# A change to a kernel

A Trainium2 kernel in raw Bass. Each change is traced through the code before it is run; then its result is given, and at the end why.

## The inputs

From the reference program:

~~~python
D_MODEL = 1024
BATCH = 1
SEQ = 1024
DEPTH = 2
GRID_W = 64
CTX_LEN = 256
N_MIXERS = 4
N_A = (DEPTH + 3) // N_MIXERS
N_B = (DEPTH + 2) // N_MIXERS
N_C = (DEPTH + 1) // N_MIXERS
N_D = DEPTH // N_MIXERS
EPS = 1e-6
ROPE_THETA = 10000.0
Q_BLOCK = 128
D_RNN = 1280
RG_BLOCKS = 8
RG_BW = D_RNN // RG_BLOCKS
RG_CONV = 4
RG_CONV_LEFT = 2
RG_C = 8.0
NA_HEADS = 16
NA_DH = D_MODEL // NA_HEADS
NA_KR = 8
NA_KC = 16
GQA_HEADS = 16
GQA_KV = 4
GQA_GROUP = GQA_HEADS // GQA_KV
GQA_DH = D_MODEL // GQA_HEADS
DIFF_HEADS = 8
DIFF_DH = D_MODEL // (2 * DIFF_HEADS)
D_FF = 2816
FFN_CONV = 3
kernel_name = 'hybrid_interleaved_diffusion_trunk'
_drawn_inputs = setup_inputs
def setup_inputs(seed: int = 0) -> dict:
    key = jax.random.key(seed)
    ks = iter(jax.random.split(key, 40))
    f32 = jnp.float32
    D = D_MODEL
    def nrm(shape, scale):
        return jax.random.normal(next(ks), shape, f32) * scale
    def gain(shape):
        return 1.0 + nrm(shape, 0.05)
    u = jax.random.uniform(next(ks), (N_A, 2, D_RNN), f32, 0.9, 0.999)
    return {
        'x': nrm((BATCH, SEQ, D), 1.0),
        'c': nrm((BATCH, D), 1.0),
        'ctx': nrm((BATCH, CTX_LEN, D), 1.0),
        'c_ctx': nrm((D,), 1.0),
        'mod_w': nrm((DEPTH, D, 6 * D), 0.5 * D ** -0.5),
        'mod_b': nrm((DEPTH, 6 * D), 0.02),
        'norm1_g': gain((DEPTH, D)),
        'norm2_g': gain((DEPTH, D)),
        'rg_w_in': nrm((N_A, D, 2 * D_RNN), D ** -0.5),
        'rg_conv_w': nrm((N_A, RG_CONV, D_RNN), RG_CONV ** -0.5),
        'rg_conv_b': nrm((N_A, D_RNN), 0.02),
        'rg_wa': nrm((N_A, 2, RG_BLOCKS, RG_BW, RG_BW), RG_BW ** -0.5),
        'rg_ba': nrm((N_A, 2, D_RNN), 0.02),
        'rg_wx': nrm((N_A, 2, RG_BLOCKS, RG_BW, RG_BW), RG_BW ** -0.5),
        'rg_bx': nrm((N_A, 2, D_RNN), 0.02),
        'rg_lam': jnp.log(u) - jnp.log1p(-u),
        'rg_w_out': nrm((N_A, D_RNN, D), D_RNN ** -0.5),
        'na_w_in': nrm((N_B, D, 3 * D), D ** -0.5),
        'na_rpb': nrm((N_B, NA_HEADS, 2 * NA_KR - 1, 2 * NA_KC - 1), 0.1),
        'na_w_out': nrm((N_B, D, D), D ** -0.5),
        'gqa_w_in': nrm((N_C, D, (GQA_HEADS + 2 * GQA_KV) * GQA_DH), D ** -0.5),
        'gqa_q_norm': gain((N_C, GQA_DH)),
        'gqa_k_norm': gain((N_C, GQA_DH)),
        'gqa_w_out': nrm((N_C, GQA_HEADS * GQA_DH, D), (GQA_HEADS * GQA_DH) ** -0.5),
        'diff_w_in': nrm((N_D, D, 3 * D), D ** -0.5),
        'diff_lq1': nrm((N_D, DIFF_DH), 0.1),
        'diff_lk1': nrm((N_D, DIFF_DH), 0.1),
        'diff_lq2': nrm((N_D, DIFF_DH), 0.1),
        'diff_lk2': nrm((N_D, DIFF_DH), 0.1),
        'diff_subln_g': gain((N_D, 2 * DIFF_DH)),
        'diff_w_out': nrm((N_D, D, D), D ** -0.5),
        'ffn_w_up': nrm((DEPTH, D, 2 * D_FF), D ** -0.5),
        'ffn_conv_w': nrm((DEPTH, FFN_CONV, 2 * D_FF), FFN_CONV ** -0.5),
        'ffn_conv_b': nrm((DEPTH, 2 * D_FF), 0.02),
        'ffn_w_down': nrm((DEPTH, D_FF, D), D_FF ** -0.5),
        'final_g': gain((D,)),
    }
def setup_inputs(seed=0):
    import zlib
    import numpy as np
    out = dict(_drawn_inputs(seed))
    spreads = {}
    factors = {'norm2_g': 2.751,
     'rg_conv_b': 2.989,
     'rg_ba': 31.759,
     'rg_bx': 8.0,
     'na_rpb': 41.196,
     'ffn_conv_b': 7.325}
    for name, (base, spread) in spreads.items():
        noise = np.random.default_rng([zlib.crc32(name.encode()), seed]).standard_normal(out[name].shape)
        drawn = base * np.exp(spread * noise) if base else spread * noise
        out[name] = jnp.asarray(drawn.astype(out[name].dtype))
    for name, factor in factors.items():
        out[name] = (out[name] * factor).astype(out[name].dtype)
    return out
~~~

## The kernel

This version passes the check below. Parts that the changes do not touch are left out, as marked.

~~~python
from contextlib import ExitStack
import concourse.bass as bass
from concourse import mybir
F32 = mybir.dt.float32
F32R = mybir.dt.float32r
ALU = mybir.AluOpType
ACT = mybir.ActivationFunctionType
AX_X = mybir.AxisListType.X
ds = bass.ds
P = 128
D = 1024
SEQ = 1024
CTX = 256
# ... lines 14 to 23 left out
DH = 64
# ... lines 25 to 27 left out
QC = 16
NCB = GW // QC
KC = 32
KC_AT = [min(max(QC * b - NA_KC // 2, 0), GW - KC) for b in range(NCB)]
QR = P // QC
NCH = 5
EPS = 1e-6
MASKED = -1.0e30
BANK = 512
# ... lines 37 to 65 left out
    def __init__(self, eng, sem, base=0):
        self.eng, self.sem, self.base, self.n = eng, sem, base, 0
# ... lines 68 to 74 left out
    def put(self, name, shape, dt=F32):
        n = 4
        for s in shape[1:]:
            n *= s
        t = self.nc.alloc_sbuf_tensor_at(name, shape, dt, offset=self.at)
        self.at += (n + 31) // 32 * 32
        return t
    def same_place(self):
        return Plan(self.nc, self.at)
def build(nc, t, out):
# ... lines 85 to 89 left out
    def sem(name):
        phase_sems.append(nc.alloc_semaphore(name))
        return phase_sems[-1]
# ... lines 93 to 97 left out
    m.sem = sem
# ... lines 99 to 104 left out
    m.ident = pl.put("ident", [P, P])
# ... lines 106 to 123 left out
    m.oT = [Plan(nc, ring_at + (2 + FIRST_PLACE[0]) % 3 * D * 4).put("oT0", [P, SEQ])]
    span = 3 * D * 4
    far = span - KR * P * 4
    m.oraw = [Plan(nc, ring_at + far * i).put(f"oraw{i}", [P, KR, P]) for i in range(2)]
    m.oH = [Plan(nc, ring_at + span + far * i).put(f"oH{i}", [P, KR, P], F32R) for i in range(2)]
    m.oL = [Plan(nc, ring_at + 2 * span + far * i).put(f"oL{i}", [P, KR, P], F32R) for i in range(2)]
    z_at = pl.at
    m.zH = pl.put("zH", [P, KD, TOK], F32R)
    m.zLraw = Plan(nc, pl.at).put("zLraw", [P, KD, TOK])
    m.zL = pl.put("zL", [P, KD, TOK], F32R)
    zp = Plan(nc, z_at)
    m.xraw = zp.put("xraw", [P, TOK // P, D])
    m.vraw = Plan(nc, ring_at + 2 * D * 4).put("vraw", [P, VT, P])
    m.masked = Plan(nc, ring_at + span + 2 * D * 4).put("masked", [P, (2 * NA_KR - 1) * KC])
    zp = Plan(nc, z_at)
    m.outT = zp.put("outT", [P, SEQ // P, D])
    arena = pl.at
    a = Plan(nc, arena)
    m.res = a.put("res", [P, KD, TOK])
    w = a.same_place()
    wp = a.same_place()
    m.rstd1 = wp.put("rstd1", [P, TOK])
    wp = [wp, wp, wp, Plan(nc, ring_at + span), Plan(nc, ring_at + 2 * span)]
    m.modring = [p.put(f"modring{i}", [P, MODG]) for i, p in enumerate(wp)]
    m.sq = w.put("sq", [P, 2, TOK])
    m.ztmp_p = Plan(nc, a.at).put("ztmp_p", [P, 2, BANK])
    tp = Plan(nc, a.at)
    m.sq_t = tp.put("sq_t", [P, 3, BANK])
    m.ztmp_t = tp.put("ztmp_t", [P, 2, BANK])
    w = a.same_place()
    m.G = w.put("G", [P, TOK])
    m.V = w.put("V", [P, TOK])
    m.hH = w.put("hH", [P, 2, TOK], F32R)
    m.hL = w.put("hL", [P, 2, TOK], F32R)
    m.acc = w.put("acc", [P, TOK])
    m.diag_p = w.put("diag_p", [P, BANK // P, P])
    w = Plan(nc, arena)
    m.qH, m.qL, m.kH, m.kL = [], [], [], []
    for i in range(2):
        if i == 1:
            m.vstage = w.same_place().put("vstage", [P, 8, BANK])
        m.qH.append(w.put(f"qH{i}", [P, SEQ], F32R))
        m.qL.append(w.put(f"qL{i}", [P, SEQ], F32R))
# ... lines 167 to 173 stand in the diff
    w = Plan(nc, arena)
    m.xH = w.put("xH", [P, TOK], F32R)
    m.x = Plan(nc, w.at).put("x", [P, TOK])
    m.xL = w.put("xL", [P, TOK], F32R)
    m.xrH = w.put("xrH", [P, TOK], F32R)
    m.xr = Plan(nc, w.at).put("xr", [P, TOK])
    m.xrL = w.put("xrL", [P, TOK], F32R)
    m.A2 = Plan(nc, w.at).put("A2", [P, TOK])
    m.xS = w.put("xS", [P, TOK], F32R)
    m.GG = w.put("GG", [P, TOK])
    m.A = w.put("A", [P, TOK])
    m.RT = [None, None, None, w.put("RT3", [P, TOK])]
    m.RT[0] = w.put("RT0", [P, TOK])
    m.RT[1] = w.put("RT1", [P, TOK])
    t_at = w.at
    m.T = w.put("T", [P, 4, TOK])
    m.RT[2] = w.put("RT2", [P, TOK])
    m.GG2 = Plan(nc, arena).put("GG2", [P, TOK])
    m.A3 = m.x
    wp = Plan(nc, arena + 2 * TOK * 4)
    m.o1H = wp.put("o1H", [P, KR, P], F32R)
    m.o1L = wp.put("o1L", [P, KR, P], F32R)
    m.o1raw = Plan(nc, modring_at).put("o1raw", [P, KR, P])
    wp = Plan(nc, t_at)
    m.yH9, m.yL8, m.yL9, m.yH8 = [wp.put(n, [P, TOK], F32R) for n in ("yH9", "yL8", "yL9", "yH8")]
    w.at = max(w.at, arena + (KD + 2) * TOK * 4 + 4 * 13 * P * 4)
    m.modrow = w.put("modrow", [P, BANK])
    sm = Plan(nc, nc.sbuf_usable_end // 32 * 32 - 64)
    m.rowstat = sm.put("rowstat", [P, 2, 8])
    m.ps = es.enter_context(nc.psum_tensor("ps", [P, 8 * BANK], F32))
    with es:
        run(setup)
        run(front)
        run(back)
def front(nc, m):
    norm2, norm1 = Pieces(nc, m, "n01", 0, 1, TOK, m.ztmp_p), Pieces(nc, m, "n10", 1, 0, TOK, m.ztmp_t)
    att = attention(nc, m, norm1)
    up = ffn(nc, m, 0, TOK, norm2, norm1, att)
    pr = rg_out(nc, m, norm2, up)
    rg = rglru(nc, m, pr)
# ... lines 214 to 249 left out
def mod_turn(nc, m):
    for b in range(4):
        last = nc.tensor.transpose(m.ps[:, MISC + b * P:MISC + (b + 1) * P], m.modrow[:, b * P:(b + 1) * P], m.ident[:, :])
# ... lines 253 to 269 left out
def setup(nc, m):
    t, sem, ps = m.t, m.sem, m.ps
    NT = TOK // P
    x_in = [sem(f"su_x_in{i}") for i in range(NT)]
# ... lines 274 to 298 left out
    def channels(name, a):
        out = []
        for k in range(a.shape[0]):
            for h in range(2):
# ... lines 303 to 309 left out
                out.append((m.vraw[at % P:at % P + 1, at // P, :].rearrange("a (b c) -> a b c", c=RB), half[:, P:RG_BW].unsqueeze(0)))
# ... lines 311 to 318 left out
    with nc.Block() as block:
        @block.sync
        def _(sp):
            for dst, a in first_dmas:
                sp.dma_start(dst, a).then_inc(first_in, 16)
            for i in range(NT):
# ... lines 325 to 337 left out
        def _(gp):
            mo = Order(gp, const)
            mo(nc.gpsimd.memset(m.ident[:, :], 0.0))
            mo(nc.gpsimd.affine_select(out=m.ident[:, :], in_=m.ident[:, :], compare_op=ALU.not_equal, fill=1.0, base=0,
# ... lines 342 to 358 left out
        def _(pe):
# ... lines 360 to 365 left out
            nc.tensor.transpose(ps[:, MISC:MISC + P], m.vraw[:, 0, :], m.ident[:, :]).then_inc(vec_T, 1)
            for i in range(NT):
# ... lines 368 to 370 left out
                for f in range(KD):
                    ins = nc.tensor.transpose(ps[:, x_bank(i) + f * P:x_bank(i) + f * P + P], m.xraw[:, i, f * P:(f + 1) * P], m.ident[:, :])
# ... lines 373 to 386 left out
            for i in range(1, VT):
                n = min(P, N_VEC - i * P)
                ins = nc.tensor.transpose(ps[:, VEC_BANK + (i - 1) * P:VEC_BANK + (i - 1) * P + n], m.vraw[0:n, i, :], m.ident[0:n, 0:n])
# ... lines 390 to 394 left out
        def _(act):
# ... lines 396 to 398 left out
            nc.scalar.activation(m.vec[:, 0:P], ps[:, MISC:MISC + P], ACT.Copy).then_inc(vec_ready, 1)
# ... lines 400 to 402 left out
            for i in range(NT):
                act.wait_ge(x_in[i], 16)
                nc.scalar.activation(m.zLraw[:, :, :].rearrange("p k n -> p (k n)")[:, i * D:(i + 1) * D], m.xraw[:, i, :], ACT.Square, accum_out=m.root[:, i:i + 1]).then_inc(summed, 1)
            act.wait_ge(summed, NT)
            act.wait_ge(const, 4)
            nc.scalar.activation(m.root[:, :], m.root[:, :], ACT.Sqrt, bias=m.eps[:, :], scale=1.0 / D).then_inc(rooted, 1)
# ... lines 409 to 411 left out
            ao(nc.scalar.activation(m.lru[:, 0, :], m.lru[:, 0, :], ACT.Exp, scale=-1.0))
# ... lines 413 to 415 left out
            nc.scalar.activation(m.lru[:, 3, :], m.lru[:, 2, :], ACT.Tanh, scale=0.5).then_inc(act_ln, 1)
            for i, (c, n) in enumerate(chunks(TOK)):
                act.wait_ge(spread, i + 1)
                nc.scalar.activation(m.rstd1[:, c:c + n], ps[:, RSTD_BANK + c:RSTD_BANK + c + n], ACT.Copy).then_inc(rstd_ready, 1)
            act.wait_ge(w_in_raw, 16 * HALF)
            act.wait_ge(mod_used, KD - 3)
            for n in range(2):
                nc.scalar.activation(m.wH[:, n, :], m.wraw[:, n, :], ACT.Copy).then_inc(w_high, 1)
            act.wait_ge(vec_T, 2)
            nc.scalar.activation(m.vec[:, P:N_VEC], ps[:, VEC_BANK:VEC_BANK + N_VEC - P], ACT.Copy).then_inc(vec_ready, 1)
        @block.vector
        def _(dve):
# ... lines 428 to 432 left out
            for i in range(NT):
                copy(i)
            dve.wait_ge(rooted, 1)
            nc.vector.reciprocal(m.root[:, :], m.root[:, :]).then_inc(inverted, 1)
            dve.wait_ge(inverted, 1)
            nc.vector.tensor_tensor(m.diag[:, :, :], m.ident[:, :].unsqueeze(1).to_broadcast([P, NT, P]),
                                    m.root[:, :].unsqueeze(2).to_broadcast([P, NT, P]), ALU.mult).then_inc(diagonal, 1)
# ... lines 440 to 442 left out
            dve.wait_ge(res_ready, NT)
# ... lines 444 to 460 left out
def lru_constants(nc, m, dve, vo, a_order, lru_ready, act_ln):
# ... lines 462 to 465 left out
    vo(nc.vector.reciprocal(r[4], r[4]))
    vo(nc.vector.scalar_tensor_tensor(out=r[3], in0=r[3], scalar=2.0, in1=r[4], op0=ALU.mult, op1=ALU.mult))
    vo(nc.vector.tensor_tensor(r[3], r[3], r[0], ALU.subtract))
    vo(nc.vector.reciprocal(r[1], r[1]))
# ... lines 470 to 477 left out
class Pieces:
    BANKS = (7, 6, 5)
    def __init__(self, nc, m, tag, l, which, ntok, ztmp):
# ... lines 481 to 485 left out
        self.scaled, self.high, self.low = [m.sem(f"{tag}_{n}") for n in ("scaled", "high", "low")]
# ... lines 487 to 496 left out
    def sums(self, pe, c, sq, squares, adds):
# ... lines 498 to 506 left out
    def root(self, act, c):
# ... lines 508 to 510 left out
        self.nc.scalar.activation(self.m.root[:, at // P:(at + n) // P], self.m.ps[:, b:b + n // P], ACT.Sqrt,
                                  bias=self.m.eps[:, :], scale=1.0 / D).then_inc(self.rooted, 1)
    def inverse(self, dve, c):
# ... lines 514 to 517 left out
        nc.vector.reciprocal(root, root).then_inc(self.inverted, 1)
# ... lines 519 to 521 left out
        nc.vector.tensor_tensor(m.diag_p[:, 0:n // P, :], m.ident[:, :].unsqueeze(1).to_broadcast([P, n // P, P]),
                                root.unsqueeze(2).to_broadcast([P, n // P, P]), ALU.mult).then_inc(self.diagonal, 1)
# ... lines 524 to 532 left out
    def place(self, q):
        c, k = divmod(q, KD)
        at, n = self.pieces[c]
        return c, k, at, n, 0 if at < SEQ else 1
    def z_high(self, act, q):
        m = self.m
        c, k, at, n, s = self.place(q)
        act.wait_ge(self.scaled, q + 1)
        self.nc.scalar.activation(m.zH[:, k, at:at + n], self.ztmp[:, q % 2, 0:n], ACT.Identity,
                                  bias=m.mod[:, self.l, s, self.shift + k:self.shift + k + 1]).then_inc(self.high, 1)
    def z(self, dve, q):
        nc, m = self.nc, self.m
        if q < self.n * KD:
# ... lines 546 to 549 left out
            nc.vector.scalar_tensor_tensor(out=self.ztmp[:, q % 2, 0:n], in0=m.res[:, k, at:at + n], scalar=m.gain[:, self.l, self.which, s, k:k + 1],
                                           in1=self.rstd(c), op0=ALU.mult, op1=ALU.mult).then_inc(self.scaled, 1)
# ... lines 552 to 578 left out
def rglru(nc, m, nxt):
    t, sem, ps = m.t, m.sem, m.ps
# ... lines 581 to 603 left out
    for h in range(2):
        for b in range(NB):
# ... lines 606 to 608 left out
            elif h == 0:
# ... lines 610 to 614 left out
    for kind, h, j in units:
        if kind in "xg":
            blocks.append((kind, h, j))
        elif kind == GATES[0]:
# ... lines 619 to 678 left out
    def gpsimd(gp):
# ... lines 680 to 685 left out
        def stack(h, b):
# ... lines 687 to 689 left out
            elif h > 0:
# ... lines 691 to 693 left out
        def whole(h, b):
# ... lines 695 to 697 left out
            elif tile(h, b) > 0:
# ... lines 699 to 704 left out
        def bias_rows(n):
            for q in range(8 * n, 8 * n + 8):
                first = min(max(q - NA_KC // 2, 0), GW - NA_KC)
                at = first - KC_AT[q // QC]
# ... lines 709 to 796 left out
    def place(q):
        c, k = divmod(q, KD)
# ... lines 799 to 804 left out
    def z_mid(act, q):
        z, gain, shift = z_terms(q)
        nc.scalar.activation(z, z, ACT.Identity, scale=gain, bias=shift).then_inc(z_mid_act, 1)
# ... lines 808 to 815 left out
    def z_high_part(act, q):
# ... lines 817 to 826 left out
        nc.scalar.activation(m.zH[:, k, at:at + n], z, ACT.Copy).then_inc(z_high, 1)
# ... lines 828 to 836 left out
    def scalar(act):
        def split(n):
# ... lines 839 to 844 left out
            if kind in "xg":
                nc.scalar.activation(m.wH[:, n % 3, :], m.wraw[:, n % 3, :], ACT.Copy).then_inc(w_high, 1)
            else:
                rows = P if kind == "main" else 3 * RB
                nc.scalar.activation(m.wH[0:rows, n % 3, 0:4 * RG_BW], m.wraw[0:rows, n % 3, 0:4 * RG_BW], ACT.Copy).then_inc(w_high, 1)
        def conv(h, j):
# ... lines 851 to 853 left out
            elif tile(h, j) > 0 and j < REM:
# ... lines 855 to 858 left out
            nc.scalar.activation(xbuf(j), src_of(("x", h, j)), ACT.Identity, scale=vcol(m, "rg_conv_w", 2 * KR + i),
                                 bias=vcol(m, "rg_conv_b", i)).then_inc(x_mid, 1)
            split(B[("x", h, j)] + 3)
        def high(h, j):
            act.wait_ge(x_conv, xn(h, j) + 1)
            nc.scalar.activation(xhigh(j), xbuf(j), ACT.Copy).then_inc(x_high, 1)
# ... lines 865 to 874 left out
        def gates(h, b):
            prior = (h, b - 1) if b > 0 else (h - 1, NB - 1)
            for n, kind in enumerate(GATES):
# ... lines 878 to 883 left out
                nc.scalar.activation(m.T[:, i, :], src_of((kind, h, b)), ACT.Tanh, scale=0.5,
# ... lines 885 to 887 left out
        def rest(h, b):
# ... lines 889 to 894 left out
            for i, kind in enumerate(KINDS):
                nc.scalar.activation(m.RT[i][rows, :], src[RB * i:RB * i + RB, :], ACT.Tanh, scale=0.5,
# ... lines 897 to 903 left out
        def decays(h, b, d):
# ... lines 905 to 915 left out
            nc.scalar.activation(a, tr, ACT.Exp, scale=lrucol(m, 2, i), bias=lrucol(m, 2, i)).then_inc(a_ready, 1)
        def squares(h, b, d):
# ... lines 918 to 921 left out
            nc.scalar.activation(tr, tr, ACT.Tanh, scale=lrucol(m, 0, i), bias=lrucol(m, 0, i)).then_inc(t2_ready, 1)
# ... lines 923 to 927 left out
        def last_high(j):
            act.wait_ge(y_product, 1 if j < REM else 2)
            act.wait_ge(scans, chain_at(1, NB - 1, 1) + 1 if j < REM else chain_at(1, REM, 0) + 1)
            nc.scalar.activation(m.yH8[:, :] if j < REM else m.yH9[:, :], gate_out(1, j), ACT.Copy).then_inc(y_high, 1)
# ... lines 932 to 946 left out
        for h in range(2):
            for b in range(NB):
# ... lines 949 to 951 left out
                rest(h, b)
# ... lines 953 to 962 left out
                elif h == 0:
# ... lines 964 to 994 left out
    def vector(dve):
        to = Order(dve, taps_order)
        do = Order(dve, dir_order)
        def split(n):
# ... lines 999 to 1005 left out
            elif kind == "main":
# ... lines 1007 to 1085 left out
        for h in range(2):
            for b in range(NB):
# ... lines 1088 to 1103 left out
                elif h == 0:
# ... lines 1105 to 1122 left out
                else:
                    nxt.w_low(dve, 1)
                    nxt.w_low(dve, 0)
# ... lines 1126 to 1130 left out
                    nxt.w_low(dve, 2)
# ... lines 1132 to 1163 left out
def rg_out(nc, m, norm, nxt):
    sem, ps = m.sem, m.ps
# ... lines 1166 to 1236 left out
    def w_high_of(act, mt):
# ... lines 1238 to 1241 left out
        elif mt == 1:
            act.wait_ge(rg.unit_done, rg.last_units[0] + 1)
            act.wait_ge(rg.whole_x, KR)
        elif mt == 2:
# ... lines 1246 to 1248 left out
        nc.scalar.activation(oH(mt), oraw(mt), ACT.Copy).then_inc(w_high, 1)
# ... lines 1250 to 1252 left out
    def high(act, k):
        act.wait_ge(y_in[k], 16)
        nc.scalar.activation(yH(k), m.zLraw[:, k, :], ACT.Copy).then_inc(y_high, 1)
# ... lines 1256 to 1296 left out
    def tensor(pe):
# ... lines 1298 to 1337 left out
        for c, (at, n) in enumerate(norm.pieces):
            for k in range(K):
                if c == 1 and k == 4:
                    norm.sums(pe, 0, last_sq(0), LAST + 1, LAST + 1)
                if c == 2 and k == 7:
                    norm.sums(pe, 1, last_sq(1), LAST + 2, LAST + 1)
# ... lines 1344 to 1386 left out
    part.w_high, part.w_low, part.high, part.low = w_high_of, w_low_of, high, low
    part.sync, part.scalar, part.gpsimd, part.tensor, part.vector = sync, scalar, gpsimd, tensor, vector
    return part
def project(nc, m, l, w, K, ntok, norm, nxt):
    sem, ps = m.sem, m.ps
# ... lines 1392 to 1428 left out
    def scalar(act):
        def high(mt):
# ... lines 1431 to 1433 left out
            nc.scalar.activation(m.oH[mt % 2][:, 0:K, :], m.oraw[mt % 2][:, 0:K, :], ACT.Copy).then_inc(w_high, 1)
# ... lines 1435 to 1445 left out
        for k in range(K):
# ... lines 1447 to 1449 left out
            nc.scalar.activation(yH(k)[:, 0:ntok], yraw(k), ACT.Copy).then_inc(y_high, 1)
# ... lines 1451 to 1471 left out
    def tensor(pe):
# ... lines 1473 to 1493 left out
        for c, (at, n) in enumerate(norm.pieces):
            for k in range(K):
                if c == 1 and k == 4:
                    norm.sums(pe, 0, last_sq(0), LAST + 1, LAST + 1)
                if c == 2 and k == 7:
                    norm.sums(pe, 1, last_sq(1), LAST + 2, LAST + 1)
# ... lines 1500 to 1503 left out
    def vector(dve):
        def w_low(mt):
            s = mt % 2
            dve.wait_ge(w_high, mt + 1)
            nc.vector.tensor_tensor(m.oL[s][:, 0:K, :], m.oraw[s][:, 0:K, :], m.oH[s][:, 0:K, :].bitcast(F32), ALU.subtract).then_inc(w_ready, 1)
# ... lines 1509 to 1526 left out
        w_low(0)
        for k in range(K):
            if k == 4:
                w_low(1)
            dve.wait_ge(y_high, k + 1)
            nc.vector.tensor_tensor(yL(k)[:, 0:ntok], yraw(k), yH(k)[:, 0:ntok].bitcast(F32), ALU.subtract).then_inc(y_ready, 1)
        for mt in range(KD - 2):
            add(mt)
            w_low(mt + 2)
# ... lines 1536 to 1551 left out
def ffn(nc, m, l, ntok, norm, tail, nxt):
    t, sem, ps = m.t, m.sem, m.ps
# ... lines 1554 to 1568 left out
    NG = KF // 2
# ... lines 1570 to 1573 left out
    BLOCKS = 6 * NG - 2
# ... lines 1575 to 1595 left out
        before = 2 if s == 0 else 1
# ... lines 1597 to 1602 left out
    def sync(sp):
# ... lines 1604 to 1617 left out
        for j in range(2):
            load("d", NG, j, slot(False, j), BLOCKS + j)
# ... lines 1620 to 1631 left out
    def tensor(pe):
# ... lines 1633 to 1637 left out
        def first_pair():
            for c, (at, n) in enumerate(norm.pieces):
                for u in range(2):
# ... lines 1641 to 1645 left out
                    for k in range(KD):
                        if (c, u) == (0, 0) and norm.n == 3:
                            if k == 1:
                                norm.spread(pe, 1)
                            if k == 5:
                                norm.sums(pe, 2, m.sq[:, (KD - 1) % 2, norm.pieces[2][0]:], KD + 2, KD)
                        if (c, u) == (0, 0) and norm.n == 2:
                            if k == 4:
                                norm.sums(pe, 1, m.sq[:, (KD - 1) % 2, norm.pieces[1][0]:], KD + 1, KD)
# ... lines 1655 to 1738 left out
        pe.wait_ge(w_ready, BLOCKS + 2)
        for c in range(tail.n):
            pe.wait_ge(h_ready, KF + c)
            for mt in range(KD):
                if (c, mt) == (1, LATE):
                    tail.sums(pe, 0, tail_sq(0, KD - 1), KD, KD)
                if KD * c + mt == KD + LATE + 3:
                    tail.spread(pe, 0)
                if (c, mt) == (2, 5):
                    tail.sums(pe, 1, tail_sq(1, KD - 1), 2 * KD, 2 * KD - 1)
                item(c, mt)
    def early_scalar(act):
        act.wait_ge(raw_in[0], 16)
        act.wait_ge(part.prev.unit_done, KD - 1)
        nc.scalar.activation(m.wH[:, place(0), :], m.wraw[:, place(0), :], ACT.Copy).then_inc(w_high, 1)
    def scalar(act):
        def split(first, i, u0, k, n=1):
            for k in range(k, k + n):
# ... lines 1757 to 1762 left out
                nc.scalar.activation(m.wH[:, place(s), :], m.wraw[:, place(s), :], ACT.Copy).then_inc(w_high, 1)
# ... lines 1764 to 1772 left out
        def group(part_, i, b0, u0, first):
# ... lines 1774 to 1776 left out
            for kind, j in part_:
                if kind != "d":
# ... lines 1779 to 1786 left out
                    nc.scalar.activation(dst[:, 0:ntok], src, ACT.Identity, scale=fcol(m, l, 1, col), bias=fcol(m, l, 3, col)).then_inc(mid, 1)
# ... lines 1788 to 1791 left out
                    else:
                        act.wait_ge(h_full, 2 * i + j + 1)
                        nc.scalar.activation(m.hH[:, j, 0:ntok], m.V[:, 0:ntok], ACT.Copy).then_inc(h_high, 1)
# ... lines 1795 to 1801 left out
        def last_unit(src, done, col):
            def high(n, at, end):
                act.wait_ge(h_full, KF + n)
                nc.scalar.activation(m.hH[:, 1, at:end], m.V[:, at:end], ACT.Copy).then_inc(h_high, 1)
            full = 0
            for c, (at, n) in enumerate(banks):
# ... lines 1808 to 1811 left out
                nc.scalar.activation(m.V[:, at:at + n], src[:, at:at + n], ACT.Identity, scale=fcol(m, l, 1, col), bias=fcol(m, l, 3, col)).then_inc(mid, 1)
# ... lines 1813 to 1990 left out
        for mt in range(KD):
            add(0, mt)
        for mt in range(4):
            add(1, mt)
        if tail.n == 3:
            nxt.early_vector(dve)
            add(1, 4)
            add(1, 5)
            tail.inverse(dve, 0)
            add(1, 6)
            add(1, 7)
            for mt in range(4):
                tail.z(dve, mt)
                add(2, mt)
            tail.z(dve, 4)
            for mt in range(4, KD):
                add(2, mt)
            tail.inverse(dve, 1)
        else:
            add(1, 4)
            tail.inverse(dve, 0)
            add(1, 5)
            add(1, 6)
            nxt.early_vector(dve, 0)
            add(1, 7)
            nxt.early_vector(dve, 1)
    part.mod_used = mod_used
    part.early_scalar, part.early_vector = early_scalar, early_vector
    part.sync, part.scalar, part.gpsimd, part.tensor, part.vector = sync, scalar, gpsimd, tensor, vector
    return part
def fcol(m, l, row, col):
    at = VEC_AT["ffn_conv_b"] + l * 2 * KF if row == 3 else VEC_AT["ffn_conv_w"] + (l * 3 + row) * 2 * KF
    return m.vec[:, ds(col + at, 1)]
def attention(nc, m, norm):
    t, sem, ps = m.t, m.sem, m.ps
    def place(i):
        return (i + FIRST_PLACE[0]) % 3
    raw_in = [sem("na_raw_in0"), sem("na_raw_in1")]
    w_high, w_ready = sem("na_w_high"), sem("na_w_ready")
    spilled, constants = sem("na_spilled"), sem("na_constants")
# ... lines 2031 to 2037 stand in the diff
    NT = NP * NR
    w_in = t["na_w_in"][0].rearrange("(k p) n -> p k n", p=P)
    part = Bag()
    SCALE = DH ** -0.5
    KEY_ROW = [0, 4]
    KEY_ROWS = [11, 12]
    LOCAL = [n * KC for n in KEY_ROWS]
    WIDTH = [n + CTX for n in LOCAL]
    S_BANK = [0, 2]
# ... lines 2047 to 2053 stand in the diff
    PER = len(PIECES)
    CUTS = [(2, 4), (8, 9), (11, 14), (16, 20), (24, 26), (28, 30), (32, 35), (40, 40)]
    FINISHED_AT = {0: 0, 2: 1, 3: 2, 5: 3, 6: 4}
    V_BANKS = (5, 6, 7, 0, 3, 1, 4, 2)
    ROUNDS = [[(0, tt, b) for tt, b in enumerate(V_BANKS)],
              [(0, 8, 5), (0, 9, 6)] + [(1, tt, b) for tt, b in enumerate(V_BANKS[2:])],
              [(1, 6, 5), (1, 7, 6), (1, 8, 7), (1, 9, 4)]]
    ITEMS = [item for items in ROUNDS for item in items]
    ROUND_AT = [0, 8, 16]
    ROUND_BLOCKS = [range(2, 6), range(6, 14), range(14, 18)]
    V_LAST = [blocks[-1] for blocks in ROUND_BLOCKS]
    N_FIRST = 18
    BLOCKS = N_FIRST + 2 * (NP - 1)
    LAST_BLOCK = 3 * KF
    LAST_UNIT = 2 * KF + KD * (KF // 2 - 1) + len(chunks(TOK)) - 1
    def where(g):
        i, it = divmod(g, NR)
        return i, it // 2, it % 2
    def chunk_list(h):
        a = LOCAL[h]
        return [(c, min(P, a - c)) for c in range(0, a, P)] + [(a, P), (a + P, P)]
    def grid(x):
        return x.rearrange("p (r c) -> p r c", c=GW)
    def block_done(eng, n):
        if n < 2:
            eng.wait_ge(kq_done, PER)
        elif n in V_LAST:
            eng.wait_ge(v_done, (8, 16, 20)[V_LAST.index(n)])
        elif n < N_FIRST:
            eng.wait_ge(v_block, n - 1 - sum(q < n for q in V_LAST))
        else:
            j = (n - N_FIRST) // 2 + 1
            eng.wait_ge(kq_done, PER * j + (3 if (n - N_FIRST) % 2 == 0 else 5))
    def evacuated(eng, e):
        if e % 2 == 0:
            eng.wait_ge(v_act, e // 2 + 1)
        else:
            eng.wait_ge(v_dve, e // 2 + 1)
    def sync(sp):
        def raw(n):
            if n >= BLOCKS:
# ... lines 2095 to 2104 left out
            elif n in ROUND_BLOCKS[1]:
# ... lines 2106 to 2111 left out
        def bias(s):
            if s >= NP * NCB:
                return
            i, cb = divmod(s, NCB)
            if s >= 2:
                sp.wait_ge(s_biased, 4 * (s - 1))
            for h in range(2):
                for q in range(QR):
                    r = QR * h + q
                    row = min(max(r - NA_KR // 2, 0), ROWS - NA_KR)
                    at, dr = (row - KEY_ROW[h]) * KC, row - r + NA_KR - 1
                    src = m.biasT[2 * i:2 * i + 2, QC * cb:QC * cb + QC, dr:dr + NA_KR, :].rearrange("h q r c -> q h (r c)")
                    sp.dma_start(m.bias[QC * q:QC * q + QC, s % 2, h, :, at:at + NA_KR * KC], src).then_inc(bias_in[s % 2], 16)
        def values(s):
            if s >= NP * NCB:
                return
            i, cb = divmod(s, NCB)
# ... lines 2129 to 2131 left out
            for a in range(4):
                sp.dma_start(m.v[KC * a:KC * a + KC, s % 3, :, :], lat[a, KC_AT[cb]:KC_AT[cb] + KC]).then_inc(v_in[s % 3], 16)
        def context(i):
            if i >= NP:
                return
            if i >= 2:
                sp.wait_ge(o_done, NR * (i - 1))
# ... lines 2139 to 2143 left out
        def store_o(i):
            sp.wait_ge(o_ready, NR * (i + 1))
            sp.dma_start(m.yT[i][:, 0:SEQ], m.oT[i % 2][:, :]).then_inc(o_out, 16)
# ... lines 2147 to 2161 left out
        for n in range(10, 18):
            raw(n)
        for e in range(8, 16):
            store_v(e)
        sp.wait_ge(part.prev.mod_used, 3 * KD)
        sp.wait_ge(v_out, 16 * 16)
        values(0)
        context(0)
        values(1)
        raw(18)
        raw(19)
        for e in range(16, 20):
            store_v(e)
        raw(20)
        raw(21)
        for s in range(NP * NCB):
            i, cb = divmod(s, NCB)
            bias(s + 2)
            if cb == 0 and i > 0:
                store_o(i - 1)
            if s + 2 == NP // 2 * NCB:
                sp.wait_ge(v_out, 16 * 20)
            values(s + 2)
            if cb == 0:
                context(i + 1)
            elif cb == 2:
                raw(22 + 2 * i)
            elif cb == 3:
                raw(23 + 2 * i)
        store_o(NP - 1)
        sp.wait_ge(o_out, 16 * NP)
    def w_low(gp, n):
        if n >= BLOCKS:
            return
        gp.wait_ge(w_high, n + 1)
        b = place(n % 3)
        nc.gpsimd.tensor_tensor(m.wL[:, b, :], m.wraw[:, place(n % 2), :], m.wH[:, b, :].bitcast(F32), ALU.subtract).then_inc(w_ready, 1)
    def early_gpsimd(gp):
        pass
    def early_vector(dve):
# ... lines 2202 to 2212 stand in the diff
        gp.wait_ge(spilled, 16 * KD)
# ... lines 2214 to 2228 stand in the diff
            if g == 0:
                evacuated(pe, 12)
                evacuated(pe, 15)
            else:
                pe.wait_ge(s_biased, 2 * g)
            pe.wait_ge(kq_low, PER * (i + 1))
            n, row = LOCAL[h], KEY_ROW[h]
            for j, (q, k) in enumerate(((m.qH, m.kH), (m.qH, m.kL), (m.qL, m.kH))):
                q, k = q[i % 2], k[i % 2]
                for where_ in ("local", "context"):
                    for hd in range(2):
                        p0, at = DH * hd, S_BANK[hd] * BANK
                        qs = q[p0:p0 + DH, (NCB * h + cb) * P:(NCB * h + cb + 1) * P]
                        if where_ == "local":
                            out = ps[:, at + BANK - n:at + BANK].rearrange("p (r c) -> p r c", c=KC)
                            ks = grid(k[p0:p0 + DH, 0:SEQ])[:, row:row + KEY_ROWS[h], KC_AT[cb]:KC_AT[cb] + KC]
                        else:
                            out = ps[:, at + BANK:at + BANK + CTX]
                            ks = k[p0:p0 + DH, SEQ:TOK]
                        ins = nc.tensor.matmul(out, qs, ks, start=(j == 0), stop=(j == 2))
            ins.then_inc(s_done, 1)
        def transpose(g, hd, c):
            at, n = chunk_list(g % 2)[c]
            to = T_BANK[hd] * BANK + c * P if c < MAIN else REST_AT + hd * P
# ... lines 2253 to 2259 stand in the diff
                    pe.wait_ge(*((pT_dve, g) if hd else (pT_act, 2 * g - 1)))
                for c in range(MAIN):
                    ins = transpose(g, hd, c)
                ins.then_inc(t_done, 1)
            if g == 0:
                evacuated(pe, 17)
            else:
# ... lines 2267 to 2274 stand in the diff
            if g >= 1:
                pe.wait_ge(o_ready, g)
            if h == 0:
                pe.wait_ge(v_in[s % 3], 64 * (s // 3 + 1))
                if cb == 0:
                    pe.wait_ge(ctx_in[i % 2], 16 * (i // 2 + 1))
            pe.wait_ge(pT_dve, g + 1)
            pe.wait_ge(pT_act, 2 * g + 2)
            for c, (at, n) in enumerate(chunk_list(h)):
# ... lines 2284 to 2290 stand in the diff
                p, k = divmod(x, KD)
                kind, at, n = PIECES[p]
                b = N_FIRST + 2 * (j - 1) + (0 if kind == "k" else 1)
                if k == 0:
                    if p in (0, 3):
                        pe.wait_ge(w_ready, b + 1)
                    if (j, p) == (1, 0):
                        evacuated(pe, 18)
                    else:
                        pe.wait_ge(kq_low, PER * j + p)
                wH, wL = m.wH[:, place(b % 3), k * P:(k + 1) * P], m.wL[:, place(b % 3), k * P:(k + 1) * P]
                for i, (w, z) in enumerate(((wH, m.zH), (wH, m.zL), (wL, m.zH))):
                    ins = nc.tensor.matmul(ps[:, FILL_BANK * BANK:FILL_BANK * BANK + n], w, z[:, k, at:at + n],
                                           start=(k == 0 and i == 0), stop=(k == KD - 1 and i == 2))
                if k == KD - 1:
                    ins.then_inc(kq_done, 1)
        def first_pair():
            for c, (at, n) in enumerate(norm.pieces):
                for u in range(2 if c < 2 else 1):
                    if c == 0:
                        pe.wait_ge(w_ready, u + 1)
                        pe.wait_ge(part.prev.item_added, 2 * KD + 3 * (u + 1))
                    if (c, u) == (0, 1):
                        norm.spread(pe, 2)
                    for k in range(KD):
                        if (c, u) == (0, 0):
                            if k == 1:
                                norm.spread(pe, 1)
                            if k == 5:
                                norm.sums(pe, 2, m.sq_t[:, (3 * KD - 1) % 3, :], 3 * KD, 3 * KD - 2)
                        if u == 0:
                            norm.wait_z(pe, c, k)
                        ins = piece_steps(nc, m, 3 * u, c, at, n, k, m.wH[:, place(u), :], m.wL[:, place(u), :])
                    ins.then_inc(kq_done, 1)
        def v_round(x, blocks):
            items, at = ROUNDS[x], ROUND_AT[x]
            per = 1 if x == 1 else 2
            for n in blocks:
                pe.wait_ge(w_ready, n + 1)
                for q in range(per):
                    k = per * (n - ROUND_BLOCKS[x][0]) + q
                    for e, (hf, tt, b) in enumerate(items):
                        if k == 0:
                            if x == 0 and b < 5:
                                pe.wait_ge(kq_low, [bank for _, _, _, bank in FIRST_PIECES].index(b) + 1)
                            elif x > 0:
# ... lines 2337 to 2353 left out
        for g in range(NT):
            i, it = divmod(g, NR)
            w = (it + 1) % NR
            j = i + 1 if w else i + 2
            a0 = CUTS[w - 1][1] if w else 0
            a1, b1 = CUTS[w]
            if g + 1 < NT:
                scores(g + 1)
            if j < NP:
                fill(j, a0, a1)
            if g >= 1:
                values(g - 1)
            turn(g)
            if j < NP:
                fill(j, a1, b1)
        values(NT - 1)
    def split(act, n):
        if n >= BLOCKS:
            return
        act.wait_ge(raw_in[n % 2], 16 * (n // 2 + 1))
        if n == 0:
            act.wait_ge(part.prev.unit_done, LAST_UNIT)
        elif n < 3:
            act.wait_ge(part.prev.item_done, 3 * KD)
        else:
            block_done(act, n - 3)
        nc.scalar.activation(m.wH[:, place(n % 3), :], m.wraw[:, place(n % 2), :], ACT.Copy).then_inc(w_high, 1)
    def early_scalar(act):
        split(act, 0)
    def piece(j, p):
        kind, at, n, b = FIRST_PIECES[p] if j == 0 else (*PIECES[p], FILL_BANK)
        high, low = ((m.kH, m.kL) if kind == "k" else (m.qH, m.qL))
        high, low, src = high[j % 2][:, at:at + n], low[j % 2][:, at:at + n], ps[:, b * BANK:b * BANK + n]
        if kind == "q":
            high, low = [x.rearrange("p (b r c) -> p r b c", b=NCB, c=QC) for x in (high, low)]
            src = src.rearrange("p (r b c) -> p r b c", b=NCB, c=QC)
        return kind, high, low, src
    def scalar(act):
        def exp(g, hd):
            act.wait_ge(s_biased, 2 * g + hd + 1)
            s = m.S[:, g % 2, hd, 0:WIDTH[g % 2]]
            nc.scalar.activation(s, s, ACT.Exp, scale=-1.0, bias=m.rowstat[:, g % 2, hd:hd + 1],
                                 accum_out=m.rowstat[:, g % 2, 2 + hd:3 + hd]).then_inc(exp_done, 1)
        def turned(g):
# ... lines 2398 to 2404 stand in the diff
            if (j, p) == (1, 0):
                act.wait_ge(v_out, 16 * len(ITEMS))
            nc.scalar.activation(dst, src, ACT.Copy, scale=SCALE if kind == "k" else 1.0).then_inc(kq_high, 1)
        def v_copy(x):
            for e in range(ROUND_AT[x], ROUND_AT[x] + len(ROUNDS[x]), 2):
                act.wait_ge(v_done, e + 1)
                if x > 0:
                    act.wait_ge(v_out, 16 * ROUND_AT[x])
                b = ITEMS[e][2]
                nc.scalar.activation(m.vstage[:, e % 8, :], ps[:, b * BANK:(b + 1) * BANK], ACT.Copy).then_inc(v_act, 1)
        norm.z_high(act, 4)
        split(act, 1)
        norm.z_high(act, 5)
        norm.z_high(act, 6)
        norm.root(act, 2)
        for q in range(7, norm.n * KD):
            norm.z_high(act, q)
            if q == 12:
                split(act, 2)
        act.wait_ge(spilled, 16 * KD)
        for p in range(PER):
            high(0, p)
        for n in range(3, 8):
            split(act, n)
        v_copy(0)
        for n in range(8, 16):
            split(act, n)
        v_copy(1)
        split(act, 16)
        split(act, 17)
        split(act, 18)
        exp(0, 0)
        exp(0, 1)
        split(act, 19)
        v_copy(2)
        for g in range(NT):
            i, it = divmod(g, NR)
            if g + 1 < NT:
                exp(g + 1, 0)
                exp(g + 1, 1)
            if it in FINISHED_AT and i + 1 < NP:
                high(i + 1, FINISHED_AT[it])
            turned(g)
            if it == 1:
                split(act, 20 + 2 * i)
            elif it == 4:
                split(act, 21 + 2 * i)
    def vector(dve):
        def bias_and_max(g, hd):
            i, cb, h = where(g)
            s = g // 2
            if hd == 0:
                dve.wait_ge(s_done, g + 1)
                if h == 0:
                    dve.wait_ge(bias_in[s % 2], 256 * (s // 2 + 1))
            at, n = S_BANK[hd] * BANK + BANK - LOCAL[h], WIDTH[h]
            nc.vector.tensor_tensor_reduce(m.S[:, g % 2, hd, 0:n], ps[:, at:at + n], m.bias[:, s % 2, h, hd, 0:n], -1.0, 3.0e38, ALU.add, ALU.min,
# ... lines 2462 to 2468 stand in the diff
        def out(g):
            i, cb, h = where(g)
# ... lines 2471 to 2478 stand in the diff
            if kind == "k":
                nc.vector.scalar_tensor_tensor(out=dst, in0=src, scalar=SCALE, in1=high.bitcast(F32), op0=ALU.mult, op1=ALU.subtract).then_inc(kq_low, 1)
            else:
                nc.vector.tensor_tensor(dst, src, high.bitcast(F32), ALU.subtract).then_inc(kq_low, 1)
        def v_copy(x):
            for e in range(ROUND_AT[x] + 1, ROUND_AT[x] + len(ROUNDS[x]), 2):
                dve.wait_ge(v_done, e + 1)
                if x > 0:
                    dve.wait_ge(v_out, 16 * ROUND_AT[x])
                b = ITEMS[e][2]
                nc.vector.tensor_copy(m.vstage[:, e % 8, :], ps[:, b * BANK:(b + 1) * BANK]).then_inc(v_dve, 1)
        for q in range(5, 8):
            norm.z(dve, q)
        norm.inverse(dve, 2)
        for q in range(8, norm.n * KD + 1):
            norm.z(dve, q)
        dve.wait_ge(spilled, 16 * KD)
        for p in range(PER):
            low(0, p)
        v_copy(0)
        v_copy(1)
        bias_and_max(0, 0)
        bias_and_max(0, 1)
        v_copy(2)
        inverse(0)
        for g in range(NT):
            i, it = divmod(g, NR)
            if g + 1 < NT:
                bias_and_max(g + 1, 0)
                bias_and_max(g + 1, 1)
            if it in FINISHED_AT and i + 1 < NP:
                low(i + 1, FINISHED_AT[it])
            if g >= 1:
                out(g - 1)
            turned(g)
            if g + 1 < NT:
                inverse(g + 1)
        out(NT - 1)
    part.early_scalar, part.early_gpsimd, part.early_vector = early_scalar, early_gpsimd, early_vector
    part.sync, part.scalar, part.gpsimd, part.tensor, part.vector = sync, scalar, gpsimd, tensor, vector
    return part
def final(nc, m, norm):
    ps = m.ps
    normed, turned, low_half, high_half, stored = [m.sem("fin_" + n) for n in ("normed", "turned", "low_half", "high_half", "stored")]
    part = Bag()
    NT = SEQ // P
# ... lines 2525 to 2529 left out
    def scaled(dve, q):
        c, k = divmod(q, KD)
# ... lines 2532 to 2535 left out
    def early_vector(dve, q):
        scaled(dve, q)
    def sync(sp):
        for i in range(NT):
# ... lines 2540 to 2542 left out
        sp.wait_ge(stored, 16 * NT)
# ... lines 2544 to 2547 left out
    def tensor(pe):
        def turn(i):
# ... lines 2550 to 2555 left out
            for k in range(KD):
                ins = nc.tensor.transpose(ps[:, half(i) + k * P:half(i) + (k + 1) * P], m.res[:, k, i * P:(i + 1) * P], m.ident[:, :])
            ins.then_inc(turned, 1)
        norm.sums(pe, 1, m.sq_t[:, (2 * KD - 1) % 3, :], 2 * KD, 2 * KD - 1)
        turn(0)
        norm.spread(pe, 1)
        for i in range(1, NT):
            turn(i)
    def scalar(act):
        norm.root(act, 1)
        for i in range(NT):
            act.wait_ge(turned, i + 1)
            nc.scalar.activation(m.outT[:, i, 0:BANK], ps[:, half(i):half(i) + BANK], ACT.Copy).then_inc(low_half, 1)
    def vector(dve):
# ... lines 2570 to 2572 left out
        for q in range(2, KD):
            scaled(dve, q)
        norm.inverse(dve, 1)
        for i in range(PER):
            out(i)
            scaled(dve, KD + 2 * i)
            scaled(dve, KD + 2 * i + 1)
        for i in range(PER, NT):
# ... lines 2581 to 2604 left out
~~~

## The check

Each version is built for the chip and then run in the instruction-level simulator with its race detector on. The run must end, and the outputs must be finite and agree with the reference within bounds. A version can fail by a data race, a semaphore race, a deadlock, NaN or inf, wrong values, a read of memory that it has not written, or a refusal by the build. The simulator fills memory that was never written with NaN and refuses most reads of bytes that still belong to an earlier tile.

## Change 1, to the kernel above

~~~diff
--- before.py
+++ after.py
@@ -167,7 +167,9 @@
         m.kH.append(w.put(f"kH{i}", [P, TOK], F32R))
         m.kL.append(w.put(f"kL{i}", [P, TOK], F32R))
     m.S = w.put("S", [P, 2, 2, NCH * P])
-    m.pT = w.put("pT", [P, 2, NCH, P])
+    m.pT = w.put("pT", [P, 2, NCH - 1, P])
+    m.rest = w.put("rest", [P, 2, 3 * P])
+    m.share = w.put("share", [P, 2, P])
     m.bias = w.put("bias", [P, 2, 2, 2, NCH * P])
     m.oT.append(w.put("oT1", [P, SEQ]))
     assert w.at <= nc.sbuf_usable_end // 32 * 32 - 64
@@ -2031,7 +2033,7 @@
     kq_done, kq_high, kq_low = [sem("na_" + n) for n in ("kq_done", "kq_high", "kq_low")]
     v_block, v_done, v_act, v_dve, v_out = [sem("na_" + n) for n in ("v_block", "v_done", "v_act", "v_dve", "v_out")]
     v_in, ctx_in, bias_in = [sem(f"na_v_in{i}") for i in range(3)], [sem(f"na_ctx_in{i}") for i in range(2)], [sem(f"na_bias_in{i}") for i in range(2)]
-    s_done, s_biased, exp_done, recip, scaled = [sem("na_" + n) for n in ("s_done", "s_biased", "exp_done", "recip", "scaled")]
+    s_done, s_biased, exp_done, recip = [sem("na_" + n) for n in ("s_done", "s_biased", "exp_done", "recip")]
     t_done, pT_act, pT_dve, o_done, o_ready, o_out = [sem("na_" + n) for n in ("t_done", "pT_act", "pT_dve", "o_done", "o_ready", "o_out")]
     NP = KD
     NR = 2 * NCB
@@ -2047,7 +2049,8 @@
     MAIN = BANK // P
     T_BANK = [4, 5]
     REST_AT = 6 * BANK
-    O_AT = 6 * BANK + 2 * P
+    SHARE_AT = 6 * BANK + 2 * P
+    O_AT = 6 * BANK + 3 * P
     FILL_BANK = 7
     PIECES = [("k", 0, BANK), ("k", BANK, BANK), ("k", SEQ, CTX), ("q", 0, BANK), ("q", BANK, BANK)]
     FIRST_PIECES = [("k", 0, BANK, 0), ("q", 0, BANK, 3), ("k", BANK, BANK, 1), ("q", BANK, BANK, 4), ("k", SEQ, CTX, 2)]
@@ -2202,11 +2205,6 @@
         dve.wait_ge(w_high, 1)
         nc.vector.tensor_tensor(m.wL[:, place(0), :], m.wraw[:, place(0), :], m.wH[:, place(0), :].bitcast(F32), ALU.subtract).then_inc(w_ready, 1)
     def gpsimd(gp):
-        def scale(g):
-            gp.wait_ge(recip, g + 1)
-            for hd in range(2):
-                x = m.S[:, g % 2, hd, 0:WIDTH[g % 2]]
-                nc.gpsimd.tensor_scalar(x, x, m.rowstat[:, g % 2, 4 + hd:5 + hd], None, ALU.mult).then_inc(scaled, 1)
         w_low(gp, 1)
         w_low(gp, 2)
         gp.wait_ge(norm.low, norm.n * KD)
@@ -2214,15 +2212,8 @@
         for h in range(2):
             nc.gpsimd.memset(m.bias[:, :, h, :, 0:LOCAL[h]], MASKED).then_inc(constants, 1)
             nc.gpsimd.memset(m.bias[:, :, h, :, LOCAL[h]:WIDTH[h]], 0.0).then_inc(constants, 1)
-        for n in range(3, 20):
+        for n in range(3, BLOCKS):
             w_low(gp, n)
-        for g in range(NT):
-            i, it = divmod(g, NR)
-            scale(g)
-            if it == 1:
-                w_low(gp, 20 + 2 * i)
-            elif it == 4:
-                w_low(gp, 21 + 2 * i)
     def tensor(pe):
         def scores(g):
             i, cb, h = where(g)
@@ -2253,7 +2244,7 @@
             return nc.tensor.transpose(ps[0:n, to:to + P], m.S[:, g % 2, hd, at:at + n], m.ident[:, :])
         def turn(g):
             for hd in range(2):
-                pe.wait_ge(scaled, 2 * g + hd + 1)
+                pe.wait_ge(exp_done, 2 * g + hd + 1)
                 if g == 0:
                     evacuated(pe, (19, 16)[hd])
                 else:
@@ -2267,8 +2258,9 @@
                 pe.wait_ge(pT_act, 2 * g)
                 pe.wait_ge(o_ready, g)
             for hd in range(2):
-                ins = transpose(g, hd, MAIN)
-            ins.then_inc(t_done, 1)
+                transpose(g, hd, MAIN)
+            pe.wait_ge(recip, g + 1)
+            nc.tensor.transpose(ps[:, SHARE_AT:SHARE_AT + P], m.share[:, g % 2, :], m.ident[:, :]).then_inc(t_done, 1)
         def values(g):
             i, cb, h = where(g)
             s = g // 2
@@ -2284,7 +2276,7 @@
                 v = m.v[0:n, s % 3, KEY_ROW[h] // 4 + c, :] if at < LOCAL[h] else m.vctx[:, i % 2, (at - LOCAL[h]) // P, :]
                 for hd in range(2):
                     p0 = DH * hd
-                    ins = nc.tensor.matmul(ps[p0:p0 + DH, O_AT:O_AT + P], v[:, p0:p0 + DH], m.pT[0:n, hd, c, :], start=(c == 0), stop=(c == NCH - 1))
+                    ins = nc.tensor.matmul(ps[p0:p0 + DH, O_AT:O_AT + P], v[:, p0:p0 + DH], (m.pT[0:n, hd, c, :] if c < MAIN else m.rest[0:n, g % 2, hd * P:(hd + 1) * P]), start=(c == 0), stop=(c == NCH - 1))
             ins.then_inc(o_done, 1)
         def fill(j, lo, hi):
             for x in range(lo, hi):
@@ -2398,7 +2390,7 @@
             act.wait_ge(t_done, 3 * g + 1)
             nc.scalar.activation(m.pT[:, 0, 0:MAIN, :].rearrange("p c q -> p (c q)"), ps[:, T_BANK[0] * BANK:(T_BANK[0] + 1) * BANK], ACT.Copy).then_inc(pT_act, 1)
             act.wait_ge(t_done, 3 * g + 3)
-            nc.scalar.activation(m.pT[:, :, MAIN, :], ps[:, REST_AT:REST_AT + 2 * P].rearrange("p (h q) -> p h q", h=2), ACT.Copy).then_inc(pT_act, 1)
+            nc.scalar.activation(m.rest[:, g % 2, :], ps[:, REST_AT:REST_AT + 3 * P], ACT.Copy).then_inc(pT_act, 1)
         def high(j, p):
             kind, dst, _, src = piece(j, p)
             act.wait_ge(kq_done, PER * j + p + 1)
@@ -2462,7 +2454,8 @@
                                            m.rowstat[:, g % 2, hd:hd + 1]).then_inc(s_biased, 1)
         def inverse(g):
             dve.wait_ge(exp_done, 2 * g + 2)
-            nc.vector.reciprocal(m.rowstat[:, g % 2, 4:6], m.rowstat[:, g % 2, 2:4]).then_inc(recip, 1)
+            nc.vector.reciprocal(m.share[:, g % 2, :].rearrange("p (h d) -> p h d", h=2),
+                                 m.rowstat[:, g % 2, 2:4].unsqueeze(2).to_broadcast([P, 2, DH])).then_inc(recip, 1)
         def turned(g):
             dve.wait_ge(t_done, 3 * g + 2)
             nc.vector.tensor_copy(m.pT[:, 1, 0:MAIN, :].rearrange("p c q -> p (c q)"), ps[:, T_BANK[1] * BANK:(T_BANK[1] + 1) * BANK]).then_inc(pT_dve, 1)
@@ -2471,8 +2464,8 @@
             dve.wait_ge(o_done, g + 1)
             if g % NR == 0 and i >= 2:
                 dve.wait_ge(o_out, 16 * (i - 1))
-            nc.vector.tensor_copy(grid(m.oT[i % 2][:, :])[:, QR * h:QR * h + QR, QC * cb:QC * cb + QC],
-                                  ps[:, O_AT:O_AT + P].rearrange("p (r c) -> p r c", c=QC)).then_inc(o_ready, 1)
+            sums, share = [x.rearrange("p (r c) -> p r c", c=QC) for x in (ps[:, O_AT:O_AT + P], m.rest[:, g % 2, 2 * P:3 * P])]
+            nc.vector.tensor_tensor(grid(m.oT[i % 2][:, :])[:, QR * h:QR * h + QR, QC * cb:QC * cb + QC], sums, share, ALU.mult).then_inc(o_ready, 1)
         def low(j, p):
             kind, high, dst, src = piece(j, p)
             dve.wait_ge(kq_high, PER * j + p + 1)
~~~

### Trace

1. The hunks, in order.
- Layout: `m.pT` shrinks to 4 chunks per head; `m.rest` [P,2,384] and `m.share` [P,2,128] are new; `m.bias` and `oT1` move up.
- Semaphore `scaled` goes.
- PSUM bank 6: `SHARE_AT` = columns 256..383, `O_AT` = 384..511.
- GpSimd: `scale` goes, and `w_low` runs straight through 3..31.
- PE `turn`: waits `exp_done`, then transposes `m.share` after `recip`, carrying the third `t_done`.
- PE `values`: chunk 4 is read from `m.rest`.
- ACT `turned`: one 384-column copy into `m.rest[:, g % 2]`.
- DVE `inverse`: broadcast reciprocal into `m.share`.
- DVE `out`: multiply instead of copy.

2. Space, in bytes from `arena`. Two q/k sets take 2*(4096+4096+5120+5120) = 36864. S takes 10240, to 47104; pT 4096, to 51200; rest 3072, to 54272; share 1024, to 55296; bias 20480, to 75776; oT1 4096, to 79872. Does this exceed the assertion? The recurrent layout, with TOK = 1280, has 15 tiles of 5120 = 76800, is raised to 10*5120+26624 = 77824, and adds `modrow` at 2048, ending also at 79872. That allocation exists in the passing code, so the new end lies inside usable memory. The assertion also keeps 64 bytes for `rowstat`, and the value of `arena` is in left-out lines. Only a slack below 64 bytes would refuse it; nothing printed shows that.

3. Moved buffers against earlier tenants. `res` covers 0..40960, `sq_t` 40960..47104, `ztmp_t` 47104..51200, the FFN `acc` 71680..76800, `diag_p` 76800..78848, `modrow` 77824..79872. Does the bias memset, now reaching 75776, hit `diag_p`? No, it stops 1024 short. It hits `acc`, as the old range (to 72704) did; the memset follows `norm.low` at its last count and `spilled`, and the last norm pieces need all FFN items added. `oT1`, now 75776..79872, overlaps the end of `acc`, `diag_p` and `modrow`. Its first write is `out(8)`, after `o_done` 9, long after the PE read `acc` in `sums` and `diag_p` in `spread`, and after layer 1's modulation was used by `norm1`. Ordered. `rest` and `share` (51200..55296) lie over the old `hH`; the first writes come after `exp_done` and `t_done` of g = 0, later than the FFN matmuls in PE order.

4. PSUM bank 6. REST 0..255, SHARE 256..383, O 384..511: exactly 512 fp32 columns. Can a transpose clear bits of an open `values` group? PE issues `values(g-1)` to its last chunk before `turn(g)`, so no group is open. The two heads write partitions 0..63 and 64..127; the Trainium skill's PSUM page makes the zero region the bank times the written quadrants, so head 1's `start` leaves head 0's bits alone. Collision between engines: `turn(g)` waits `pT_act` 2g and `o_ready` g before writing the bank; ACT reads after `t_done` 3g+3; `values(g)` waits `pT_act` 2g+2; DVE reads O after `o_done` g+1. For g = 0 `evacuated(pe, 17)` covers item (1,7,6). Each access is chained to the next.

5. Counts of `t_done`: head 0 gives 3g+1, head 1 gives 3g+2, the share transpose gives 3g+3. The two rest transposes no longer increment anything. Does ACT see them? They precede the share transpose on PE, and the TensorE page states that matmuls complete in program order, so 3g+3 covers them.

6. S without the scaling pass. The exponential writes S and increments `exp_done` to 2g+hd+1, the exact value PE waits for. WAR: `bias_and_max(g+2, 0)` rewrites S slot g%2 after `s_done` g+3. `scores(g+2)` is issued in PE iteration g+1, after `turn(g)`, so all five chunks have been read. The DVE wait of 3g+2 alone would not cover chunk 4, but `s_done` does.

7. `share`. `inverse(g)` waits `exp_done` 2g+2, so both sums are present; output [P,2,64] and broadcast input [P,2,64] agree. For g = 0, 1 and 63 the value `recip` g+1 is reached once. Overwrite at g+2: `inverse(g+2)` follows `turned(g+1)` on DVE, which waits 3g+5, above 3g+3. `rowstat` 2:4 is rewritten by `exp(g+2)`, after `s_biased` 2g+5, a DVE increment later than `inverse(g)`. Safe.

8. `rest`. ACT writes slot g%2; `values(g)` reads columns hd*128 after `pT_act` 2g+2. `out(g)` reads columns 256..383 with no direct wait on ACT: is it ordered? `o_done` g+1 comes from matmuls that waited for that copy, so yes, through PE. Rewrite by g+2 needs `t_done` 3g+9, from `turn(g+2)` that waited `o_ready` g+2, which lies beyond `out(g)` and `values(g)`.
Chunk lists: LOCAL 352 gives 128,128,96 plus two contexts, 384 gives three of 128 plus two; chunk 4 is always a full 128 rows, so no unwritten row of `rest` is read. The four `pT` chunks stay in range.

9. Values. `share[q, hd*64+d]` is 1/sum(hd, q); transposed, partition hd*64+d, column q. O has partition hd*64+d and column q too, so the product is the normalised head. Exponentials are taken after subtracting the row maximum, so every sum is at least about 1 and finite. Both DVE inputs view 128 columns as 8 by 16, like the destination; one is PSUM, one SBUF, both start at partition 0. The fp32 PE operands keep the old dtype.

10. GpSimd. `w_low(n)` waits `w_high` n+1, and `split(n)` waits `block_done(n-3)`, so overwriting `wL` slot n%3 follows its PE readers. Old indices 20+2i and 21+2i for i = 0..5 are 20..31, the new range to BLOCKS = 18+14 = 32. The guards of `raw` are partly left out; an earlier low part cannot reach ahead of its own `w_high`.

11. Cycle check. `turn(g)` needs `recip` g+1. DVE issues `inverse(g)` at the end of iteration g-1, after `turned(g-1)` at 3g-1, which PE has already issued; `inverse(0)` follows `v_copy(2)`, whose items PE finished. The old `scale(g)` needed the same `recip`. No cycle forms.

12. The riskiest new access is DVE reading `m.rest` written by ACT, closed by `pe.wait_ge(pT_act, 2 * g + 2)` followed by `dve.wait_ge(o_done, g + 1)`. The residual doubt is the 64-byte margin of the space assertion. The forecast is a pass.

Verdict before the run: it passes the check (chance of passing: 88 in 100).

### Result

The version passed the check. It also gave the right result on a Trainium2 chip.

## Why change 1 passed

A near version failed with a data race:

~~~text
PsumBankConflict: PSUM bank conflict (core 0): DVE READ(ps) and the earlier PE WRITE(ps) both use PSUM bank 6, partitions 0-31, and nothing orders them: the earlier instruction is PE instruction #8443 and engine DVE is only synchronized with PE instructions through #8432.
Prior Instruction I-11131 :  PE Matmult wait:S[na_recip]>=2 out=[dt.float32@ps_set+3328:[[4096, 128], [1, 128]]] in=[dt.float32@ident_50_set:[[128, 128], [1, 128]], dt.float32@share_109_set+128:[[256, 128], [1, 128]]] start_tensor_calc=True stop_tensor_calc=True is_transpose=True tile_size=(128, 128) tile_position=(0, 0)  update:S[na_t_done]++1
[cut]
~~~

From that version to this one:

~~~diff
--- before.py
+++ after.py
@@ -2257,4 +2257,5 @@
             else:
                 pe.wait_ge(pT_act, 2 * g)
+                pe.wait_ge(o_ready, g)
             for hd in range(2):
                 transpose(g, hd, MAIN)
~~~

The easiest place to break is PSUM bank 6, which now holds the rest transposes, the share transpose at `SHARE_AT` and the sums at `O_AT`. `out(g-1)` reads the sums on DVE while PE moves on to `turn(g)`. `pe.wait_ge(o_ready, g)`, placed before the rest transposes, makes PE wait until that read is done.

The near version lacks exactly this line. Its message names the share transpose with `wait:S[na_recip]>=2`, so g = 1, writing ps column 3328 = 6*512 + 256, against a DVE read of bank 6. The DVE read is likely that of `out(0)`. `recip` cannot stand in for the wait: DVE issues `inverse(1)` at the end of loop trip 0, before `out(0)` in trip 1. `pT_act` 2g orders only ACT's copy. `out(0)` waits `o_done` 1, which ties it to the earlier PE matmuls, not to the later transpose.

The columns differ (256..383 against 384..511), yet the deciding rule, from the Trainium skill's PSUM page and the message, goes by bank and 32-partition quadrant, not by address. The kernel before the change had the same wait, protecting the same bank from the rest transposes. The passing version was also right on a chip; the near version on a chip is not run, but the PSUM page describes such overlap as a hardware error.

The trace in hindsight. Step 4 decided it: it quotes "`turn(g)` waits `pT_act` 2g and `o_ready` g before writing the bank", the very wait missing from the near version. Step 12 ranks the DVE read of `m.rest` as riskiest; the near run shows bank 6 failing once its wait is gone. Step 2 left the value of `arena` and a 64-byte margin open; the build settles that the space fits. Step 3 rested partly on left-out lines for the end of the FFN items and of the modulation, and step 10 on the partly left-out guards of `raw`; the pass supports both. Step 11 lists the `recip` chain but not the `o_ready` chain: `out(g-1)` needs `o_done` g from `values(g-1)`, issued before `turn(g)`, so it closes too.

To carry over. When a change adds a PE write to a PSUM bank whose other columns DVE still reads, check that something makes PE wait until that read is done before its first write there; a semaphore that DVE raised earlier, such as the reciprocal's, does not cover the read.
